# Reordered context products in the front projection stage, and a new SBUF placement and split schedule for the first group of FFN down-projection activations

A Trainium2 kernel in raw Bass, reviewed for correctness before it was run.

## The reference

~~~python
import jax, jax.numpy as jnp
from jax import lax
import numpy as np
D_MODEL = 2048
BATCH = 1
SEQ = 512
DEPTH = 1
GRID_W = 64
CTX_LEN = 256
MLA_HEADS = 6
MLA_NOPE = 128
MLA_ROPE = 64
MLA_V = 128
MLA_Q_LORA = 512
MLA_KV_LORA = 256
ML_HEADS = 4
ML_DH = 192
ML_CHUNK = 64
ML_CONV = 3
NA_HEADS = 4
NA_DH = 128
NA_KR = 8
NA_KC = 16
D_FF = 256 * ((8 * D_MODEL // 3 + 255) // 256)
FFN_CONV = 3
ROPE_BASE = 10000.0
EPS = 1e-6
Q_BLOCK = 128
N_MOD = 6
MLA_W = MLA_HEADS * MLA_V
ML_W = ML_HEADS * ML_DH
NA_W = NA_HEADS * NA_DH
D_MIX = MLA_W + ML_W + NA_W
IN_SIZES = (MLA_Q_LORA, MLA_KV_LORA, MLA_ROPE, ML_W, ML_W, ML_W, ML_W, 2 * ML_HEADS, 2 * ML_HEADS, NA_W, NA_W, NA_W)
D_IN = sum(IN_SIZES)
IN_OFFSETS = tuple(sum(IN_SIZES[:i + 1]) for i in range(len(IN_SIZES) - 1))
kernel_name = 'hybrid_mla_mlstm_natten_convffn_dit'
def rmsnorm(x, g):
    xf = x.astype(jnp.float32)
    y = xf * lax.rsqrt(jnp.mean(xf * xf, axis=-1, keepdims=True) + EPS)
    return (y * g.astype(jnp.float32)).astype(x.dtype)
def dwconv(x, w, b):
    k = w.shape[0]
    pad = k // 2
    y = lax.conv_general_dilated(x, w[:, None, :].astype(x.dtype), (1,), [(pad, pad)],
                                 dimension_numbers=('NWC', 'WIO', 'NWC'), feature_group_count=x.shape[-1])
    return y + b
def axial_rope(n_tokens, dim):
    t = jnp.arange(n_tokens)
    row = (t // GRID_W).astype(jnp.float32)
    col = (t % GRID_W).astype(jnp.float32)
    n_freq = dim // 4
    inv = ROPE_BASE ** (-jnp.arange(n_freq, dtype=jnp.float32) / n_freq)
    ang = jnp.concatenate([row[:, None] * inv, col[:, None] * inv], axis=-1)
    return jnp.cos(ang), jnp.sin(ang)
def apply_rope(x, cos, sin):
    xp = x.astype(jnp.float32).reshape(x.shape[:-1] + (x.shape[-1] // 2, 2))
    x1, x2 = xp[..., 0], xp[..., 1]
    y = jnp.stack([x1 * cos - x2 * sin, x1 * sin + x2 * cos], axis=-1)
    return y.reshape(x.shape).astype(x.dtype)
def ada_mod(cond, w, b):
    return jnp.split(jax.nn.silu(cond) @ w + b, N_MOD, axis=-1)
def block_attention(q, k, v, scale):
    B, S, H, dq = q.shape
    dv = v.shape[-1]
    nb = S // Q_BLOCK
    qb = jnp.moveaxis(q.reshape(B, nb, Q_BLOCK, H, dq), 1, 0)
    def attend(qi):
        s = jnp.einsum('bqhd,bkhd->bhqk', qi, k).astype(jnp.float32) * scale
        p = jax.nn.softmax(s, axis=-1).astype(v.dtype)
        return jnp.einsum('bhqk,bkhd->bqhd', p, v)
    o = lax.map(attend, qb)
    return jnp.moveaxis(o, 0, 1).reshape(B, S, H * dv)
def mla_qkv(q_lat_in, kv_lat_in, k_rope_in, q_norm, kv_norm, w_uq, w_uk, w_uv, rope):
    B, S, _ = q_lat_in.shape
    q = (rmsnorm(q_lat_in, q_norm) @ w_uq).reshape(B, S, MLA_HEADS, MLA_NOPE + MLA_ROPE)
    c_kv = rmsnorm(kv_lat_in, kv_norm)
    k_nope = (c_kv @ w_uk).reshape(B, S, MLA_HEADS, MLA_NOPE)
    v = (c_kv @ w_uv).reshape(B, S, MLA_HEADS, MLA_V)
    q_nope, q_rope = q[..., :MLA_NOPE], q[..., MLA_NOPE:]
    k_rope = k_rope_in
    if rope is not None:
        cos, sin = rope
        q_rope = apply_rope(q_rope, cos[:, None, :], sin[:, None, :])
        k_rope = apply_rope(k_rope, cos, sin)
    k_rope = jnp.broadcast_to(k_rope[:, :, None, :], (B, S, MLA_HEADS, MLA_ROPE))
    return (jnp.concatenate([q_nope, q_rope], axis=-1), jnp.concatenate([k_nope, k_rope], axis=-1), v)
def mlstm_prepare(q_in, k_in, v_in, o_in, i_in, f_in, conv_w, conv_b, i_bias, f_bias):
    B, S, _ = q_in.shape
    qk = jax.nn.silu(dwconv(jnp.concatenate([q_in, k_in], axis=-1), conv_w, conv_b))
    def heads(a):
        return a.reshape(B, S, ML_HEADS, ML_DH).transpose(0, 2, 1, 3).astype(jnp.float32)
    def gates(a, bias):
        return (a.reshape(B, S, 2, ML_HEADS) + bias).astype(jnp.float32).transpose(2, 0, 3, 1)
    q = heads(qk[..., :ML_W])
    k = heads(qk[..., ML_W:]) * (ML_DH ** -0.5)
    v = heads(v_in)
    log_i = gates(i_in, i_bias)
    log_f = jax.nn.log_sigmoid(gates(f_in, f_bias))
    o = jax.nn.sigmoid(o_in)
    return q, k, v, log_i, log_f, o
def mlstm_scan(q, k, v, log_i, log_f, state):
    B, H, S, d = q.shape
    L = ML_CHUNK
    nc = S // L
    def chunks(a):
        return jnp.moveaxis(a.reshape((B, H, nc, L) + a.shape[3:]), 2, 0)
    lower = jnp.tril(jnp.ones((L, L), dtype=bool))
    def step(carry, inp):
        C, n, m = carry
        qc, kc, vc, li, lf = inp
        b = jnp.cumsum(lf, axis=-1)
        dmat = jnp.where(lower, b[..., :, None] - b[..., None, :] + li[..., None, :], -jnp.inf)
        g = b + m[..., None]
        m_t = jnp.maximum(g, dmat.max(axis=-1))
        w_loc = jnp.exp(dmat - m_t[..., None])
        w_st = jnp.exp(g - m_t)
        a = jnp.einsum('bhtd,bhsd->bhts', qc, kc) * w_loc
        num = w_st[..., None] * jnp.einsum('bhvd,bhtd->bhtv', C, qc) + jnp.einsum('bhts,bhsv->bhtv', a, vc)
        den = w_st * jnp.einsum('bhd,bhtd->bht', n, qc) + a.sum(axis=-1)
        h = num / jnp.maximum(jnp.abs(den), jnp.exp(-m_t))[..., None]
        b_end = b[..., -1]
        e_log = b_end[..., None] - b + li
        m_new = jnp.maximum(b_end + m, e_log.max(axis=-1))
        decay = jnp.exp(b_end + m - m_new)
        e = jnp.exp(e_log - m_new[..., None])
        C_new = decay[..., None, None] * C + jnp.einsum('bhs,bhsv,bhsd->bhvd', e, vc, kc)
        n_new = decay[..., None] * n + jnp.einsum('bhs,bhsd->bhd', e, kc)
        return (C_new, n_new, m_new), h
    state, h = lax.scan(step, state, (chunks(q), chunks(k), chunks(v), chunks(log_i), chunks(log_f)))
    return state, jnp.moveaxis(h, 0, 2).reshape(B, H, S, d)
def mlstm_bidirectional(ctx_in, lat_in):
    qc, kc, vc, lic, lfc, oc = ctx_in
    ql, kl, vl, lil, lfl, ol = lat_in
    B, H, _, d = ql.shape
    h_ctx = jnp.zeros_like(qc)
    h_lat = jnp.zeros_like(ql)
    for direction in range(2):
        if direction == 1:
            flip = lambda a: jnp.flip(a, axis=2)
        else:
            flip = lambda a: a
        init = (jnp.zeros((B, H, d, d), jnp.float32), jnp.zeros((B, H, d), jnp.float32), jnp.zeros((B, H), jnp.float32))
        st_ctx, hc = mlstm_scan(flip(qc), flip(kc), flip(vc), flip(lic[direction]), flip(lfc[direction]), init)
        _, hl = mlstm_scan(flip(ql), flip(kl), flip(vl), flip(lil[direction]), flip(lfl[direction]), st_ctx)
        h_ctx = h_ctx + flip(hc)
        h_lat = h_lat + flip(hl)
    def merge(h, o):
        return (h.transpose(0, 2, 1, 3).reshape(o.shape) * o).astype(o.dtype)
    return merge(h_ctx, oc), merge(h_lat, ol)
def neighbourhood_attention(q, k, v, k_ctx, v_ctx, rpb):
    B, S, H, d = q.shape
    rows = S // GRID_W
    kr = min(NA_KR, rows)
    kc = NA_KC
    scale = d ** -0.5
    qg = q.reshape(B, rows, GRID_W, H, d)
    kg = k.reshape(B, rows, GRID_W, H, d)
    vg = v.reshape(B, rows, GRID_W, H, d)
    cols = jnp.arange(GRID_W)
    col_idx = jnp.clip(cols - kc // 2, 0, GRID_W - kc)[:, None] + jnp.arange(kc)[None, :]
    dc = col_idx - cols[:, None] + (NA_KC - 1)
    n_loc = kr * kc
    def one_row(r):
        r0 = jnp.clip(r - kr // 2, 0, rows - kr)
        kn = lax.dynamic_slice_in_dim(kg, r0, kr, axis=1)[:, :, col_idx]
        vn = lax.dynamic_slice_in_dim(vg, r0, kr, axis=1)[:, :, col_idx]
        qr = lax.dynamic_index_in_dim(qg, r, axis=1, keepdims=False)
        dr = r0 + jnp.arange(kr) - r + (NA_KR - 1)
        bias = rpb[:, dr[None, :, None], dc[:, None, :]].astype(jnp.float32)
        s_loc = jnp.einsum('bqhd,brqchd->bhqrc', qr, kn).astype(jnp.float32) * scale + bias
        s_ctx = jnp.einsum('bqhd,bkhd->bhqk', qr, k_ctx).astype(jnp.float32) * scale
        s = jnp.concatenate([s_loc.reshape(B, H, GRID_W, n_loc), s_ctx], axis=-1)
        p = jax.nn.softmax(s, axis=-1).astype(v.dtype)
        p_loc = p[..., :n_loc].reshape(B, H, GRID_W, kr, kc)
        return (jnp.einsum('bhqrc,brqchd->bqhd', p_loc, vn)
                + jnp.einsum('bhqk,bkhd->bqhd', p[..., n_loc:], v_ctx))
    o = lax.map(one_row, jnp.arange(rows))
    return jnp.moveaxis(o, 0, 1).reshape(B, S, H * d)
def token_mixers(hn_ctx, hn_lat, w_in, mla_q_norm, mla_kv_norm, mla_w_uq, mla_w_uk, mla_w_uv,
                 ml_conv_w, ml_conv_b, ml_i_bias, ml_f_bias, na_rpb, w_out, rope, need_ctx_out):
    pc = jnp.split(hn_ctx @ w_in, IN_OFFSETS, axis=-1)
    pl = jnp.split(hn_lat @ w_in, IN_OFFSETS, axis=-1)
    mq_c, mk_c, mv_c = mla_qkv(pc[0], pc[1], pc[2], mla_q_norm, mla_kv_norm, mla_w_uq, mla_w_uk, mla_w_uv, None)
    mq_l, mk_l, mv_l = mla_qkv(pl[0], pl[1], pl[2], mla_q_norm, mla_kv_norm, mla_w_uq, mla_w_uk, mla_w_uv, rope)
    mla_scale = (MLA_NOPE + MLA_ROPE) ** -0.5
    mla_lat = block_attention(mq_l, jnp.concatenate([mk_c, mk_l], axis=1), jnp.concatenate([mv_c, mv_l], axis=1), mla_scale)
    ml_ctx, ml_lat = mlstm_bidirectional(
        mlstm_prepare(pc[3], pc[4], pc[5], pc[6], pc[7], pc[8], ml_conv_w, ml_conv_b, ml_i_bias, ml_f_bias),
        mlstm_prepare(pl[3], pl[4], pl[5], pl[6], pl[7], pl[8], ml_conv_w, ml_conv_b, ml_i_bias, ml_f_bias))
    def na_heads(a):
        return a.reshape(a.shape[0], a.shape[1], NA_HEADS, NA_DH)
    nq_c, nk_c, nv_c = na_heads(pc[9]), na_heads(pc[10]), na_heads(pc[11])
    na_lat = neighbourhood_attention(na_heads(pl[9]), na_heads(pl[10]), na_heads(pl[11]), nk_c, nv_c, na_rpb)
    out_lat = jnp.concatenate([mla_lat, ml_lat, na_lat], axis=-1) @ w_out
    if not need_ctx_out:
        return None, out_lat
    mla_ctx = block_attention(mq_c, mk_c, mv_c, mla_scale)
    na_ctx = block_attention(nq_c, nk_c, nv_c, NA_DH ** -0.5)
    out_ctx = jnp.concatenate([mla_ctx, ml_ctx, na_ctx], axis=-1) @ w_out
    return out_ctx, out_lat
def conv_ffn(hn, w_up, conv_w, conv_b, w_down):
    u = dwconv(hn @ w_up, conv_w, conv_b)
    gate, val = jnp.split(u, 2, axis=-1)
    return (jax.nn.silu(gate) * val) @ w_down
def setup_inputs(seed: int = 0) -> dict:
    key = jax.random.key(seed)
    ks = jax.random.split(key, 25)
    f32 = jnp.float32
    L = DEPTH
    def nrm(i, shape, scale):
        return jax.random.normal(ks[i], shape, f32) * scale
    return {
        'x': nrm(0, (BATCH, SEQ, D_MODEL), 1.0),
        'c': nrm(1, (BATCH, D_MODEL), 1.0),
        'ctx': nrm(2, (BATCH, CTX_LEN, D_MODEL), 1.0),
        'c_ctx': nrm(3, (D_MODEL,), 1.0),
        'ada_w': nrm(4, (L, D_MODEL, N_MOD * D_MODEL), 0.5 * D_MODEL ** -0.5),
        'ada_b': nrm(5, (L, N_MOD * D_MODEL), 0.02),
        'norm1_g': 1.0 + nrm(6, (L, D_MODEL), 0.02),
        'norm2_g': 1.0 + nrm(7, (L, D_MODEL), 0.02),
        'w_in': nrm(8, (L, D_MODEL, D_IN), D_MODEL ** -0.5),
        'mla_q_norm': 1.0 + nrm(9, (L, MLA_Q_LORA), 0.02),
        'mla_kv_norm': 1.0 + nrm(10, (L, MLA_KV_LORA), 0.02),
        'mla_w_uq': nrm(11, (L, MLA_Q_LORA, MLA_HEADS * (MLA_NOPE + MLA_ROPE)), MLA_Q_LORA ** -0.5),
        'mla_w_uk': nrm(12, (L, MLA_KV_LORA, MLA_HEADS * MLA_NOPE), MLA_KV_LORA ** -0.5),
        'mla_w_uv': nrm(13, (L, MLA_KV_LORA, MLA_HEADS * MLA_V), MLA_KV_LORA ** -0.5),
        'ml_conv_w': nrm(14, (L, ML_CONV, 2 * ML_W), ML_CONV ** -0.5),
        'ml_conv_b': nrm(15, (L, 2 * ML_W), 0.02),
        'ml_i_bias': nrm(16, (L, 2, ML_HEADS), 0.1),
        'ml_f_bias': jnp.linspace(3.0, 6.0, ML_HEADS, dtype=f32) + nrm(17, (L, 2, ML_HEADS), 0.1),
        'na_rpb': nrm(18, (L, NA_HEADS, 2 * NA_KR - 1, 2 * NA_KC - 1), 0.1),
        'w_out': nrm(19, (L, D_MIX, D_MODEL), D_MIX ** -0.5),
        'ffn_w_up': nrm(20, (L, D_MODEL, 2 * D_FF), D_MODEL ** -0.5),
        'ffn_conv_w': nrm(21, (L, FFN_CONV, 2 * D_FF), FFN_CONV ** -0.5),
        'ffn_conv_b': nrm(22, (L, 2 * D_FF), 0.02),
        'ffn_w_down': nrm(23, (L, D_FF, D_MODEL), D_FF ** -0.5),
        'final_norm_g': 1.0 + nrm(24, (D_MODEL,), 0.02),
    }
def reference(x, c, ctx, c_ctx, ada_w, ada_b, norm1_g, norm2_g, w_in, mla_q_norm, mla_kv_norm,
              mla_w_uq, mla_w_uk, mla_w_uv, ml_conv_w, ml_conv_b, ml_i_bias, ml_f_bias, na_rpb, w_out,
              ffn_w_up, ffn_conv_w, ffn_conv_b, ffn_w_down, final_norm_g):
    rope = axial_rope(x.shape[1], MLA_ROPE)
    h = x
    hc = ctx
    for l in range(DEPTH):
        last = l == DEPTH - 1
        sh1, sc1, g1, sh2, sc2, g2 = ada_mod(c[:, None, :], ada_w[l], ada_b[l])
        sh1c, sc1c, g1c, sh2c, sc2c, g2c = ada_mod(c_ctx[None, :], ada_w[l], ada_b[l])
        hn_lat = rmsnorm(h, norm1_g[l]) * (1.0 + sc1) + sh1
        hn_ctx = rmsnorm(hc, norm1_g[l]) * (1.0 + sc1c) + sh1c
        mix_ctx, mix_lat = token_mixers(hn_ctx, hn_lat, w_in[l], mla_q_norm[l], mla_kv_norm[l], mla_w_uq[l],
                                        mla_w_uk[l], mla_w_uv[l], ml_conv_w[l], ml_conv_b[l], ml_i_bias[l],
                                        ml_f_bias[l], na_rpb[l], w_out[l], rope, not last)
        h = h + g1 * mix_lat
        h = h + g2 * conv_ffn(rmsnorm(h, norm2_g[l]) * (1.0 + sc2) + sh2,
                              ffn_w_up[l], ffn_conv_w[l], ffn_conv_b[l], ffn_w_down[l])
        if not last:
            hc = hc + g1c * mix_ctx
            hc = hc + g2c * conv_ffn(rmsnorm(hc, norm2_g[l]) * (1.0 + sc2c) + sh2c,
                                     ffn_w_up[l], ffn_conv_w[l], ffn_conv_b[l], ffn_w_down[l])
    return rmsnorm(h, final_norm_g)
_drawn_inputs = setup_inputs
def setup_inputs(seed=0):
    import zlib
    import numpy as np
    out = dict(_drawn_inputs(seed))
    spreads = {}
    factors = {'ctx': 3.367,
     'ada_b': 2.983,
     'norm1_g': 8.0,
     'norm2_g': 8.0,
     'mla_q_norm': 8.0,
     'mla_kv_norm': 8.0,
     'mla_w_uq': 3.843,
     'mla_w_uk': 4.146,
     'ml_conv_w': 2.955,
     'ml_conv_b': 64.0,
     'ml_i_bias': 28.896,
     'na_rpb': 8.0,
     'ffn_conv_b': 8.0,
     'final_norm_g': 8.212}
    for name, (base, spread) in spreads.items():
        noise = np.random.default_rng([zlib.crc32(name.encode()), seed]).standard_normal(out[name].shape)
        drawn = base * np.exp(spread * noise) if base else spread * noise
        out[name] = __import__('jax').numpy.asarray(drawn.astype(out[name].dtype))
    for name, factor in factors.items():
        out[name] = (out[name] * factor).astype(out[name].dtype)
    return out
~~~

## The kernel before

This version failed with a data race:

~~~text
RaceCondition: Single-core race (core 0)
READ(f_t3_6398) without proper synchronization with prior op WRITE(f_u_raw0_0_6454) that updates f_u_first_loaded0 to 16, but this READ only waited on f_u_first_loaded0 >= 0 since its last clear or decrement (2 increments before that are not counted). The prior op is SDMA packets on SWDGE queue 0 (qPoolDynamic) engines 0,1,2,3,4,5,6,7,8,9,10,11,12,13,14,15 (#108 on engine 0).
Prior Instruction I-6810 :  PL DMACopy wait:S[f_part_done]>=275 out=[dt.float32@f_u_raw0_0_6454_set:[[512, 128], [1, 512]]] in=[dt.float32@u_spill_set:[[512, 128], [1, 512]]] queue=qPoolDynamic mode=Copy oob_is_err=True cce_op=AluOpType.bypass single_packet=False ant_dge_precooked=False  update:S[f_u_first_loaded0]+=16
Current Instruction I-11278 :  PE Matmult out=[dt.float32@f_late_ps1_set:[[512, 128], [1, 256]]] in=[dt.float32r@f_t3_6398_set+768:[[4096, 128], [1, 256]], dt.float32r@f_hi0_58_set+128:[[2048, 128], [1, 128]]] start_tensor_calc=False stop_tensor_calc=False tile_size=(128, 128) tile_position=(0, 0) 
~~~

Parts that the change does not touch are left out, as marked.

~~~python
from contextlib import ExitStack
import concourse.bass as bass
from concourse import mybir
F32 = mybir.dt.float32
F32R = mybir.dt.float32r
ACT = mybir.ActivationFunctionType
ALU = mybir.AluOpType
AX_X = mybir.AxisListType.X
P = 128
DM, SEQ, CTX = 2048, 512, 256
TOK = SEQ + CTX
KT = DM // P
GRID_W = 64
ROWS = SEQ // GRID_W
MLA_H, NOPE, ROPE, MLA_V, Q_LORA, KV_LORA = 6, 128, 64, 128, 512, 256
ML_H, ML_D = 4, 192
ML_W = ML_H * ML_D
HALF = ML_D // 2
NA_H, NA_D, NA_KR, NA_KC = 4, 128, 8, 16
NA_W = NA_H * NA_D
DFF = 256 * ((8 * DM // 3 + 255) // 256)
FT = DFF // P
GROUPS = 4
GT = FT // GROUPS
MLA_SCALE = float(NOPE + ROPE) ** -0.5
NA_SCALE = float(NA_D) ** -0.5
ML_SCALE = float(ML_D) ** -0.5
EPS = 1e-6
NEG = -1e30
QT = SEQ // P
KEYT = TOK // P
RPB_W = 128
RPB_C0 = GRID_W - 1 - (NA_KC - 1)
NA_QC, NA_WC = GRID_W // QT, 2 * NA_KC
NA_LOC = ROWS * NA_WC
NA_KEYS = NA_LOC + CTX
NA_FROM = (0, 8, 24, 32)
NA_KIND = (0, 1, 1, 2)
NA_EXT = NA_WC + 16
NA_ROWS = 2 * ROWS * (NA_H - 1) + ROWS
OFF = [0]
for _n in (Q_LORA, KV_LORA, ROPE, ML_W, ML_W, ML_W, ML_W, 2 * ML_H, 2 * ML_H, NA_W, NA_W, NA_W):
    OFF.append(OFF[-1] + _n)
O_QL, O_KV, O_KR, O_MQ, O_MK, O_MV, O_MO, O_I, O_F, O_NQ, O_NK, O_NV = OFF[:-1]
def _tiles(at, width):
    return [at + P * n for n in range(width // P)]
BOTH = _tiles(O_KV, KV_LORA) + [None] + _tiles(O_NK, NA_W) + _tiles(O_MK, ML_W) + _tiles(O_MV, ML_W) + _tiles(O_NV, NA_W)
LAT = _tiles(O_QL, Q_LORA) + _tiles(O_MQ, ML_W) + _tiles(O_MO, ML_W) + _tiles(O_NQ, NA_W)
IN_TILES = BOTH + LAT
NB, NI = len(BOTH), len(IN_TILES)
NFB = 4
FIRST = BOTH[:NFB] + LAT[:1]
LATER = BOTH[NFB:] + LAT[1:]
CONV = _tiles(O_MQ, ML_W) + _tiles(O_MK, ML_W)
VALS = _tiles(O_MV, ML_W) + _tiles(O_NV, NA_W)
V_COLS = P * len(VALS)
# ... lines 57 to 64 left out
KINDS = [kind_of(col) for col in LATER]
CONVS = [u for u, kind in enumerate(KINDS) if kind == "conv"]
VU = [u for u, kind in enumerate(KINDS) if kind == "value"]
def row_of(col):
    return P * IN_TILES.index(col)
R_KR = P * IN_TILES.index(None)
R_GATE = R_KR + ROPE
# ... lines 72 to 82 left out
GROUND = 210688
RING_F = 98304
T_W0 = 48768
T_X = 142976
QG_AT = 139264
SUMS_AT = 137216
def build_program(nc, A, out):
    outer = ExitStack()
    with outer:
        def sb(name, shape, dt=F32, ctx=outer):
            return ctx.enter_context(nc.sbuf_tensor(name, shape, dt))
        def ps(name, shape, ctx):
            return ctx.enter_context(nc.psum_tensor(name, shape, F32))
        def sem(name):
            return outer.enter_context(nc.semaphore(name))
        proj = nc.dram_tensor("proj", [NI * P, TOK], F32, kind="Internal").ap()
        mix = nc.dram_tensor("mix", [DM, SEQ], F32, kind="Internal").ap()
        vtok = nc.dram_tensor("vtok", [TOK, V_COLS], F32, kind="Internal").ap()
# ... lines 101 to 125 left out
        def front_sem(name):
            spent.append(front.enter_context(nc.semaphore(name)))
# ... lines 128 to 131 left out
def stage_front(nc, A, sb, ps, sem, pool_sem, proj, vtok, ones, eps, mod, bias_ada, g1col, g2col, gfcol, sc_ffn, lat):
    HB = KT // 2
    RING = 6
    NF = NFB + 1
    ORDER = (0, 2, 1, 3, 4)
    ends = []
    with ExitStack() as ctx:
# ... lines 139 to 215 left out
        REST = NI - NF
        PAIRS = REST // 2
        MID = (NB - NFB) // 2
# ... lines 219 to 227 left out
        with nc.Block() as block:
# ... lines 229 to 293 left out
            def split_hi(act, u, s, i):
                act.wait_ge(w_ld[s], 16 * (i + 1))
                if positive(u - 1):
                    act.wait_ge(mm_ok, u - 1)
                nc.scalar.activation(w_hi[s][:, :, :], raw[s][:, :, :], ACT.Copy).then_inc(hi_ok, 1)
            def store(act, e, slot, row, width):
                act.wait_ge(ev_ok, e + 1)
# ... lines 301 to 305 left out
            def context_low(act, u):
                if width_of(u) == TOK:
                    s, slot = u % 2, (u + NF) % 2
                    act.wait_ge(mm_ok, u + 1)
                    act.wait_ge(*slot_free[u + NF])
                    nc.scalar.activation(st[slot][:, SEQ:TOK], pt[s][:, TOK:1024], ACT.Copy).then_inc(low_ok, 1)
            def take(act, u):
                s, slot, w = u % 2, (u + NF) % 2, width_of(u)
# ... lines 314 to 351 left out
            def first_out(act, e, n):
# ... lines 353 to 359 left out
                if n < 2:
                    nc.scalar.activation(t[:, :], pt[n][:, 0:TOK], ACT.Copy).then_inc(ev_ok, 1)
                elif n < NFB:
                    nc.scalar.activation(t[:, 0:SEQ], px[:, n - 2, :], ACT.Copy).then_inc(half_ok, 1)
                    nc.scalar.activation(t[:, SEQ:TOK], pt[n - 2][:, TOK:1024], ACT.Copy).then_inc(ev_ok, 1)
                    act.wait_ge(half_ok, n - 1)
                else:
# ... lines 367 to 369 left out
            def _(act):
# ... lines 371 to 386 left out
                for j in range(KT):
# ... lines 388 to 395 left out
                    act.wait_ge(fl, 2 * (j + 1))
                    nc.scalar.activation(hn_hi[:, j, :], x32(j), ACT.Copy).then_inc(hh, 1)
                split_hi(act, 0, 0, 0)
                act.wait_ge(tr, KT)
# ... lines 400 to 428 left out
            def split_lo(dve, u, s):
                dve.wait_ge(hi_ok, u + 1)
                if positive(u - 1):
                    dve.wait_ge(mm_ok, u - 1)
                nc.vector.tensor_tensor(w_lo[s][:, :, :], raw[s][:, :, :], w_hi[s][:, :, :].bitcast(F32),
                                        ALU.subtract).then_inc(lo_ok, 1)
            def ada_step(dve, k, g):
# ... lines 436 to 445 left out
            def _(dve):
# ... lines 447 to 462 left out
                for j in range(KT):
# ... lines 464 to 473 left out
                    dve.wait_ge(xn, j + 1)
                    for n, (a, b) in enumerate(((0, SEQ), (SEQ, TOK))):
                        nc.vector.tensor_scalar(x32(j, a, b), x32(j, a, b), scl[:, j, n:n + 1], mod[:, j, n:n + 1],
                                                ALU.mult, ALU.add).then_inc(fl, 1)
# ... lines 478 to 485 left out
                    dve.wait_ge(fl, 2 * (j + 1))
                    nc.vector.tensor_tensor(hn_lo[:, j, :], x32(j), hn_hi[:, j, :].bitcast(F32),
                                            ALU.subtract).then_inc(hl, 1)
                split_lo(dve, 0, 0)
                dve.wait_ge(pro_mm, KT)
                taps = 0
                def context(u):
                    if width_of(u) == TOK:
                        s, slot = u % 2, (u + NF) % 2
                        dve.wait_ge(low_ok, u + 1)
                        nc.vector.tensor_tensor(pt[s][:, SEQ:TOK], pt[s][:, SEQ:TOK], st[slot][:, SEQ:TOK], ALU.add).then_inc(ctx_ok, 1)
                def outer_taps(u):
                    nonlocal taps
# ... lines 499 to 503 left out
                    for w in (0, 2):
                        for n, (a, b) in enumerate(spans):
                            to, frm = (slice(a + 1, b), slice(a, b - 1)) if w == 0 else (slice(a, b - 1), slice(a + 1, b))
                            y = st[slot][:, to]
                            ins = nc.vector.scalar_tensor_tensor(y, pt[s][:, frm], cw[:, c, w:w + 1], y, ALU.mult, ALU.add)
                            if w == 2 and n == len(spans) - 1:
                                ins.then_inc(ps_ok[s], 1)
# ... lines 511 to 533 left out
                    at = slice(r * KT // 2, (r + 1) * KT // 2)
                    nc.vector.tensor_tensor(
                        mod[:, 2 * KT:6 * KT, 0].rearrange("p (g m) -> p g m", g=4)[:, :, at],
                        px[:, 2:4, :].rearrange("p b (m g w) -> p g (b m) w", m=4, g=4)[:, :, :, 0],
                        bias_ada[:, 2 * KT:6 * KT].rearrange("p (g m) -> p g m", g=4)[:, :, at], ALU.add).then_inc(mod_ok, 1)
                dve.wait_ge(mod_ok, 2)
                nc.vector.scalar_tensor_tensor(sc_ffn[:, :], mod[:, 4 * KT:5 * KT, 0], 1.0, g2col[:, :], ALU.add,
                                               ALU.mult).then_inc(mod_ok, 1)
                dve.wait_ge(lat["sq_ok"], 1)
                for k in range(1, Q_LORA // P):
                    if k >= 2:
                        dve.wait_ge(lat["qs_ok"], k - 1)
                    nc.vector.tensor_tensor(lat["sums"][:, 0:SEQ], lat["ql"][:, 0, :] if k == 1 else lat["sums"][:, 0:SEQ],
                                            lat["ql"][:, k, :], ALU.add).then_inc(lat["qs_ok"], 1)
            def product(pe, i, s, both):
                u = 2 * i + s
                pe.wait_ge(lo_ok, u + 1)
                if isinstance(u, int) and u < 2:
                    pe.wait_ge(ev_ok, 2 * (u + 1))
                else:
                    pe.wait_ge(ps_ok[s], i)
                halves = pt[s][:, SEQ:1024].rearrange("p (a t) -> p a t", a=2)
                for k in range(KT):
                    for n, (w, x) in enumerate(((w_hi, hn_hi), (w_hi, hn_lo), (w_lo, hn_hi))):
                        flags = dict(start=(k == 0 and n == 0), stop=(k == KT - 1 and n == 2))
                        mm = nc.tensor.matmul(pt[s][:, 0:SEQ], w[s][:, k, :], x[:, k, 0:SEQ], **flags)
                        if both and n == 0:
                            mm = nc.tensor.matmul(halves, w[s][:, k, :], hn[:, :, k, SEQ:TOK], start=(k == 0), stop=False,
                                                  skip_group_check=True)
                        if both and n == 2:
                            mm = nc.tensor.matmul(pt[s][:, SEQ:TOK], w[s][:, k, :], x[:, k, SEQ:TOK], start=False,
                                                  stop=(k == KT - 1), skip_group_check=True)
                mm.then_inc(mm_ok, 1)
            def first_products(pe, k, part):
                pe.wait_ge(hl, k + 1)
                pe.wait_ge(wfl, k + 1)
                if k == 0:
                    pe.wait_ge(rt, 2)
                for e, t in tuple(enumerate(ORDER))[part]:
                    lat = pt[t][:, 0:SEQ] if t < 2 else px[:, t - 2, :]
                    for n, (w, x) in enumerate(((wf_hi, hn_hi), (wf_hi, hn_lo), (wf_lo, hn_hi))):
                        flags = dict(start=(k == 0 and n == 0), stop=(k == KT - 1 and n == 2))
                        mm = nc.tensor.matmul(lat, w[:, k % 3, t, :], x[:, k, 0:SEQ], **flags)
                        if t < NFB:
                            c = pt[t][:, SEQ:TOK] if t < 2 else pt[t - 2][:, TOK:1024]
                            flags["start"] = flags["start"] and t < 2
                            mm = nc.tensor.matmul(c, w[:, k % 3, t, :], x[:, k, SEQ:TOK], skip_group_check=True, **flags)
                    if k == KT - 1 and e < NF - 1:
                        mm.then_inc(pro_t, 1)
                if e == NF - 1:
                    mm.then_inc(pro_mm, 1)
            def ada_block(pe, j):
                if j >= 1:
                    pe.wait_ge(row_ok, j)
                    pe.wait_ge(md, 3 * j)
                for h in range(2):
                    b = 2 * j + h
                    pe.wait_ge(blk_ld[b % RING], 16 * (b // RING + 1))
                    for r in range(HB):
                        n = HB * h + r
                        q = 32 * (n % 4)
                        mm = nc.tensor.matmul(px[q:q + 32, 3, 0:2 * P], cs[:, n, :], ring[:, b % RING, r * 2 * P:(r + 1) * 2 * P],
                                              start=(n < 4), stop=(n >= KT - 4), skip_group_check=True)
                    mm.then_inc(ada_mm, 1)
            def ada_column(pe, j):
                pe.wait_ge(row_ok, j + 1)
                for n in range(2):
                    at = 2 * P + 4 * (j % 2) + 2 * n
                    mm = nc.tensor.matmul(px[:, 3, at:at + 2], st[j % 2][:, n * P:(n + 1) * P], pick2[:, :], start=True,
                                          stop=True, skip_group_check=True)
                mm.then_inc(tr, 1)
            @block.tensor
            def _(pe):
# ... lines 607 to 649 left out
                vals(MID - 1, 1)
                product(pe, MID, 1, False)
                vals(MID, 0)
                with pe.Fori(MID + 1, KT + 1) as i:
                    product(pe, i, 0, False)
                    product(pe, i, 1, False)
                def ada_rows(r):
                    pe.wait_ge(ada_ok, 4 * KT)
# ... lines 658 to 660 left out
                    for n in range(2):
                        for g in range(4):
                            a = r * 1024 + n * 512
                            mm = nc.tensor.matmul(px[32 * g:32 * g + 32, n, :], ones[:, 0:32], acc[g][:, a:a + 512],
                                                  start=True, stop=True, skip_group_check=True)
                    mm.then_inc(sums, 1)
                def ada_turn(r):
# ... lines 668 to 674 left out
                ada_rows(0)
                product(pe, KT + 1, 0, False)
                ada_turn(0)
                ada_rows(1)
                product(pe, KT + 1, 1, False)
                ada_turn(1)
                product(pe, KT + 2, 0, False)
                product(pe, KT + 2, 1, False)
    return ends
SM_AT = 58368
ML_AT = 99840
RING_AT = ML_AT + 81920
WORK_AT = 47360
ARENA = 203776
NSM_AT = 80128
LOADED = (MLA_H * MLA_V + ML_W) // P
LOW_EARLY = 6
SLOTS_R = 5
ORDER_R = (4, 5, 0, 1, 2, 3)
def stage_mix(nc, A, sb, ps, sem, proj, vtok, mix, ones, eps, front, spent, ends, lat, early):
    rrow = nc.dram_tensor("rrow", [2 * ML_H, KEYT, SEQ], F32, kind="Internal").ap()
# ... lines 696 to 717 left out
def stage_mla(nc, A, arena, ps, sem, proj, ones, eps, ident, rqs, rows_st, front, spent, ends, ml, lat):
# ... lines 719 to 721 left out
    QK, KK = Q_LORA // P, KV_LORA // P
    HD = NOPE + ROPE
    PAIR = MLA_H // 2
# ... lines 725 to 742 left out
    R = arena.at("l_r_rows", [36, KEYT, SEQ], 178816)
# ... lines 744 to 779 left out
    JOBS = [("qn", h) for h in range(MLA_H)] + [("qr", i) for i in range(PAIR)] + \
# ... lines 781 to 1022 left out
def stage_heads(nc, A, arena, ps, sem, proj, vtok, mix, ident, ones, rqs, rows_st, mla, ml, na, early):
    with ExitStack() as ctx:
# ... lines 1025 to 1053 left out
        with nc.Block() as block:
# ... lines 1055 to 1160 left out
            def _(act):
# ... lines 1162 to 1178 left out
                def after(u):
                    if u == 10:
                        act.wait_ge(early["w_ld"], 16)
                        nc.scalar.activation(w_hi[:, :, :], w_raw[:, :, :], ACT.Copy).then_inc(early["hi_ok"], 1)
                    if u >= 11:
                        for k in range(3 * (u - 11), min(3 * (u - 11) + 3, LOADED)):
# ... lines 1185 to 1192 left out
def softmax(nc, arena, at, sem, tag, heads, score, v, scale, ident, lag, s_ps, t_ps, o_ps):
    D = P
    UNITS = heads * QT
# ... lines 1196 to 1218 left out
    def tensor(pe, drain):
        SHARE = ((0, 1), (2,), (3, 4), (5,))
# ... lines 1221 to 1308 left out
def windows(nc, arena, at, sem, na, ident, s_ps, t_ps, o_ps):
    D, LAG = P, 3
    UNITS = NA_H * QT
    KT_N = NA_KEYS // P
    LOC_T = NA_LOC // P
# ... lines 1314 to 1440 left out
def mlstm(nc, arena, sem, ml, banks, ident):
    ORDER = ORDER_R
    UNITS = ML_H * KEYT
    SLOTS = SLOTS_R
    AHEAD = 3
# ... lines 1446 to 1453 left out
    HALF_BANK = SEQ // 2
# ... lines 1455 to 1564 left out
    def vector(dve):
        def products(n):
# ... lines 1567 to 1569 left out
            if st >= QT:
                both = ring[s][:, :].rearrange("p (d t) -> p d t", d=2)
                nc.vector.scalar_tensor_tensor(both, s_ps[n % 2].unsqueeze(1).to_broadcast([P, 2, SEQ]), ML_SCALE,
                                               both, ALU.mult, ALU.mult).then_inc(a_ok, 1)
                return
            w1, w0 = lat_widths(st)
# ... lines 1576 to 1611 left out
    def tensor(pe):
        def values(n):
# ... lines 1614 to 1616 left out
            for d in (1, 0):
                for t, at in blocks(st, d):
                    if i == 0 and h >= 1 and t % 2 == 0:
                        pe.wait_ge(pt_ok if d else hs_ok, QT * (h - 1) + t + 2)
                    mm = nc.tensor.matmul(acc(d, t), ring[s][:, at * P:(at + 1) * P], v[:, st, h, :], start=(i == 0 and t % 2 == 0),
                                          stop=(i == KEYT - 1), skip_group_check=True)
            mm.then_inc(v_ok, 1)
        for n in range(UNITS):
# ... lines 1625 to 1635 left out
def stage_tail(nc, A, out, ground, ps, sem, ones, eps, mod, sc_ffn, gfcol, early):
    PLAIN = 4
    PAIRS = FT - PLAIN
    HK = KT // 2
    D0 = KT + 2 * PLAIN
    ud = nc.dram_tensor("u_spill", [FT, P, SEQ], F32, kind="Internal").ap()
    hd = nc.dram_tensor("h_spill", [P, KT, SEQ], F32, kind="Internal").ap()
    with ExitStack() as ctx:
        conv = ground.at("f_conv", [P, 2 * FT, 4], 0)
        warm = ground.at("f_root_warm", [P, 1], 1408)
        c = [ground.at(f"f_c{n}", [P, SEQ], 1536 + 2048 * n) for n in range(2)]
        y = [ground.at("f_gate", [P, SEQ], 5632), ground.at("f_val", [P, SEQ], 7680)]
        u_full = [ground.at(f"f_u{n}", [P, SEQ], 9728 + 4096 * n) for n in range(2)]
        t_hi = [ground.at(f"f_t_hi{n}", [P, HK, SEQ // 2], 15872 + 16384 * n, F32R) for n in range(2)]
        t_lo = [ground.at(f"f_t_lo{n}", [P, HK, SEQ // 2], 24064 + 16384 * n, F32R) for n in range(2)]
        first_hi = [ground.at(f"f_first_hi{n}", [P, KT, P], 15872 + 16384 * n, F32R) for n in range(2)]
        first_lo = [ground.at(f"f_first_lo{n}", [P, KT, P], 24064 + 16384 * n, F32R) for n in range(2)]
        raw = [early["raw"], ground.at("f_raw1", [P, KT, P], 73344)]
        w_hi = [early["w_hi"], ground.at("f_hi1", [P, KT, P], 81536, F32R)]
        w_lo = [early["w_lo"], ground.at("f_lo1", [P, KT, P], 89728, F32R)]
        h = ground.at("h", [P, KT, SEQ], 97920)
        t3 = ground.at("f_t3", [P, HK, SEQ], 97920, F32R)
        raws = [raw, [ground.at(f"f_raw{2 + n}", [P, KT, P], 114304 + 8192 * n) for n in range(2)]]
        t4 = [ground.at(f"f_t4_{n}", [P, w, SEQ // 2], at) for n, (w, at) in enumerate(((2, 11776), (2, 208512), (4, 138880)))]
        S_buf = [ground.at(f"f_s{n}", [P, HK, P], 130688 + 4096 * n) for n in range(3)]
        down_hi = ground.at("f_down_hi", [P, GT, P], 130688, F32R)
        down_lo = ground.at("f_down_lo", [P, GT, P], 136320, F32R)
        x_hi, x_lo, x_raw = early["x_hi"], early["x_lo"], early["x_raw"]
        h_low = ground.at("h_down", [P, KT, SEQ], 15872)
        u_at = [[97920 + 4096 * j for j in range(8)] + [159360 + 4096 * j for j in range(3)],
                [142976 + 4096 * j for j in range(4)] + [175744 + 4096 * j for j in range(7)]]
        u_hi, u_lo, u_raw = ([[ground.at(f"f_u_{n}{b}_{j}", [P, SEQ], at + skip, kind) for j, at in enumerate(u_at[b])] for b in range(2)]
                             for n, skip, kind in (("hi", 0, F32R), ("lo", 2048, F32R), ("raw", 2048, F32)))
        ssum = c[0]
        shd = ground.at("f_shift_step", [P, HK], 1440)
        rstd = ssum[:, :]
        sq = [y[0][:, :], y[1][:, :]]
        pt = [ps(f"f_ps{s}", [P, SEQ], ctx) for s in range(2)]
        pb = [ps(f"f_late_ps{s}", [P, SEQ], ctx) for s in range(2)]
        pf = [ps(f"f_first_ps{s}", [P, SEQ], ctx) for s in range(2)]
        pn = [ps(f"f_pn{n}", [P, SEQ], ctx) for n in range(2)]
        x_ld = [sem(f"o_x_loaded{n}") for n in range(2)]
        mh_ok, ml_ok = early["mh_ok"], early["ml_ok"]
        conv_ld = sem("f_conv_loaded")
        sq_ok = sem("f_square_done")
        acc = sem("f_sum_step")
        ss_ok = sem("f_sum_ready")
        rt = sem("f_root_done")
        rs = sem("f_rstd_done")
        xn = sem("f_x_normed")
        hh = sem("f_hn_hi_done")
# ... lines 1687 to 1720 left out
        HALF_T = SEQ // 2
        EARLY, LATE = slice(0, HALF_T), slice(HALF_T, SEQ)
        SUM_AT = 4
        def item(n):
            k, at = n % KT, EARLY if n < KT else LATE
            return k, at, h[:, k, at]
        bank = [[pt[0], pt[1], pb[0]], [pb[1], pf[0], pf[1]]]
        SLOT = (0, 1, 2, 3, 0, 1, 2)
        FIRST_ORDER, ORDER = (0, 1, 2, 3, 4, 5, 6), (3, 0, 1, 2, 4, 5, 6)
# ... lines 1730 to 1768 left out
        with nc.Block() as block:
# ... lines 1770 to 1870 left out
            def split_hi(act, t, s, i, kt):
                act.wait_ge(w_ld[s], 16 * (i + 1))
                if positive(t - 1):
                    act.wait_ge(mm_ok, t - 1)
                nc.scalar.activation(w_hi[s][:, 0:kt, :], raw[s][:, 0:kt, :], ACT.Copy).then_inc(hi_ok, 1)
            def square(act, t, n, m, s):
                act.wait_ge(ev_ok, t + 1)
# ... lines 1878 to 1889 left out
            def block_high(act, i, q, par, r):
# ... lines 1891 to 1898 left out
                else:
                    act.wait_ge(mm_ok, D0 - 1 + q // 2)
                nc.scalar.activation(slot_of(w_hi, q), source(par, q), ACT.Copy).then_inc(bh_ok, 1)
            def part_copy(act, i, q, par):
                act.wait_ge(pq_ok, 7 * i + q + 1)
# ... lines 1904 to 1918 left out
            def gate(act, done):
                act.wait_ge(*done)
                nc.scalar.activation(y[0][:, :], y[0][:, :], ACT.Silu).then_inc(gate_ok, 1)
            def u_high(act, g, j):
                if g == 0:
                    act.wait_ge(u_first[j // 4], 16 * min(4, GT - j // 4 * 4))
# ... lines 1925 to 1949 left out
            def middle(act, n, s):
                t = F0 + 2 * n + s
                act.wait_ge(mm_ok, t + 1)
                if n >= 1:
                    act.wait_ge(u_ok, n)
                nc.scalar.activation(y[s][:, :], (pt if n else pf)[s][:, :], ACT.Identity, bias=conv[:, 2 * n + s, 3:4],
                                     scale=conv[:, 2 * n + s, 1:2]).then_inc(mid_ok, 1)
            @block.scalar
            def _(act):
# ... lines 1959 to 1987 left out
                act.wait_ge(mm_ok, KT - 1)
                nc.scalar.activation(w_hi[0][:, :, :], raw[0][:, :, :], ACT.Copy).then_inc(hi_ok, 1)
                act.wait_ge(mm_ok, F0)
                for n in range(KT, 2 * KT):
                    high(act, n)
                    if n == KT + HK:
                        act.wait_ge(w_ld[1], 16 * (KT // 2 + 2))
                        nc.scalar.activation(w_hi[1][:, :, :], raw[1][:, :, :], ACT.Copy).then_inc(hi_ok, 1)
                act.wait_ge(conv_ld, 16)
                middle(act, 0, 0)
# ... lines 1998 to 2029 left out
                block_high(act, 0, 4, 0, 0)
                part_copy(act, 0, 1, 0)
                block_high(act, 0, 5, 0, 0)
                part_copy(act, 0, 2, 0)
                block_high(act, 0, 6, 0, 0)
                def opening(i, par, r):
                    part_copy(act, i, 0, par)
                    block_high(act, i, 4, par, r)
                    part_copy(act, i, 1, par)
                    block_high(act, i, 5, par, r)
                    part_copy(act, i, 2, par)
                    block_high(act, i, 6, par, r)
                def closing(i, par, r):
                    last = isinstance(i, int) and i == PAIRS - 1
                    if not last:
                        for q in (3, 0, 1):
                            block_high(act, i + 1, q, 1 - par, r + par)
                    else:
                        act.wait_ge(w_ld[0], 16 * (D0 // 2 + 1))
                        act.wait_ge(bl_ok, 7 * PAIRS)
                        nc.scalar.activation(down_hi[:, :, :], raw[0][:, 0:GT, :], ACT.Copy).then_inc(hi_ok, 1)
                        for j in range(GT):
                            u_high(act, 0, j)
                    block_middle(act, i, 0)
                    part_copy(act, i, 6, par)
                    if not last:
                        block_high(act, i + 1, 2, 1 - par, r + par)
                    block_middle(act, i, 1)
                    gate(act, (cv_ok, 2 * i + 1))
                def turn(i, par, r):
                    if not (isinstance(i, int) and i == 0):
                        opening(i, par, r)
                    closing(i, par, r)
                turns(act, turn)
                act.wait_ge(pq_ok, 7 * PAIRS)
                split_hi(act, D0 + 1, 1, D0 // 2, GT)
                for g in range(GROUPS):
                    final = g == GROUPS - 1
                    t = D0 + KT * g
                    i = t // 2
                    def down_pair(m):
                        if not (g == 0 and isinstance(m, int) and m == 0):
                            split_hi(act, t + 2 * m + 1, 1, i + m, GT)
                        if final:
                            square(act, t + 2 * m, KT + 3 + 2 * m, 2 * m, 0)
                        split_hi(act, t + 2 * m + 2, 0, i + m + 1, GT)
                        if final:
                            square(act, t + 2 * m + 1, KT + 4 + 2 * m, 2 * m + 1, 1)
                    if final:
# ... lines 2079 to 2081 left out
                    else:
                        for m in range(KT // 2):
                            down_pair(m)
                            if m >= 1:
                                for j in range(2 * m - 2, min(2 * m, GT)):
                                    u_high(act, g + 1, j)
                split_hi(act, t + KT - 1, 1, i + KT // 2 - 1, GT)
                nc.scalar.activation(warm[:, :], eps[:, :], ACT.Sqrt)
# ... lines 2090 to 2095 left out
            def split_lo(dve, t, s, kt):
                dve.wait_ge(hi_ok, t + 1)
                if positive(t - 1):
                    dve.wait_ge(mm_ok, t - 1)
                nc.vector.tensor_tensor(w_lo[s][:, 0:kt, :], raw[s][:, 0:kt, :], w_hi[s][:, 0:kt, :].bitcast(F32),
                                        ALU.subtract).then_inc(lo_ok, 1)
            def split_lo_into(dve, t, to, frm, high):
                dve.wait_ge(hi_ok, t)
                nc.vector.tensor_tensor(to[:, :, :], frm[:, :, :], high[:, :, :].bitcast(F32), ALU.subtract).then_inc(lo_ok, 1)
            def outer(dve, n, s):
                t = F0 + 2 * n + s
                src = (pt if n else pf)[s]
                dve.wait_ge(mid_ok, 2 * n + s + 1)
                nc.vector.scalar_tensor_tensor(y[s][:, 1:SEQ], src[:, 0:SEQ - 1], conv[:, 2 * n + s, 0:1], y[s][:, 1:SEQ],
# ... lines 2110 to 2122 left out
            def times(dve, n, par, stores, done):
# ... lines 2124 to 2127 left out
                nc.vector.tensor_tensor(u_full[par][:, :], y[0][:, :], y[1][:, :], ALU.mult).then_inc(u_ok, 1)
            def u_low(dve, g, j):
                dve.wait_ge(uh_ok, GT * g + j + 1)
                nc.vector.tensor_tensor(u_lo[g % 2][j][:, :], u_raw[g % 2][j][:, :], u_hi[g % 2][j][:, :].bitcast(F32), ALU.subtract
# ... lines 2132 to 2165 left out
            def block_low(dve, i, q, par):
                dve.wait_ge(bh_ok, split_by(i, q))
                nc.vector.tensor_tensor(slot_of(w_lo, q), source(par, q), slot_of(w_hi, q).bitcast(F32), ALU.subtract).then_inc(bl_ok, 1)
            def part_add(dve, i, q, par):
                to, at, frm, copied = {3: (0, EARLY, 1, 1), 4: (1, LATE, 0, 2), 5: (0, LATE, 2, 3)}[q]
# ... lines 2171 to 2207 left out
            def _(dve):
# ... lines 2209 to 2266 left out
                low(2 * KT - 1)
                split_lo_into(dve, F0 + 3, w_lo[0], raw[0], w_hi[0])
                outer(dve, 0, 0)
                outer(dve, 0, 1)
                split_lo_into(dve, F0 + 4, w_lo[1], raw[1], w_hi[1])
                times(dve, 0, 0, 0, (ev_ok, F0 + 2))
                for k in range(HK):
# ... lines 2274 to 2313 left out
                block_low(dve, 0, 5, 0)
                block_low(dve, 0, 6, 0)
                for q in (4, 1):
                    block_sum(dve, 1, q, 1, 0)
                def opening(i, par, r):
                    last = isinstance(i, int) and i == PAIRS - 1
                    block_low(dve, i, 4, par)
                    if not last:
                        block_sum(dve, i + 1, 4, 1 - par, r + par)
                    block_low(dve, i, 5, par)
                    if not last:
                        block_sum(dve, i + 1, 1, 1 - par, r + par)
                    block_low(dve, i, 6, par)
                def closing(i, par, r):
                    last = isinstance(i, int) and i == PAIRS - 1
                    part_add(dve, i, 3, par)
                    if not last:
                        block_low(dve, i + 1, 3, 1 - par)
                        block_sum(dve, i + 1, 2, 1 - par, r + par)
                    else:
                        split_lo_into(dve, D0 + 1, down_lo, raw[0][:, 0:GT, :], down_hi)
                    part_add(dve, i, 4, par)
                    if not last:
                        block_low(dve, i + 1, 0, 1 - par)
                    else:
                        for j in range(4):
                            u_low(dve, 0, j)
                    part_add(dve, i, 5, par)
                    if not last:
                        block_low(dve, i + 1, 1, 1 - par)
                    else:
                        for j in range(4, GT):
                            u_low(dve, 0, j)
                    block_outer(dve, i, 0)
                    if not last:
                        block_low(dve, i + 1, 2, 1 - par)
                        block_sum(dve, i + 1, 5, 1 - par, r + par)
                    block_outer(dve, i, 1)
                    times(dve, i + PLAIN, par, r + PLAIN // 2, (cv_ok, 2 * i + 2))
                def turn(i, par, r):
                    if not (isinstance(i, int) and i == 0):
                        opening(i, par, r)
                    closing(i, par, r)
                turns(dve, turn)
                split_lo(dve, D0 + 1, 1, GT)
                for g in range(GROUPS):
                    final = g == GROUPS - 1
                    t = D0 + KT * g
                    def down(m):
                        if not (g == 0 and isinstance(m, int) and m == 0):
                            split_lo(dve, t + 2 * m + 1, 1, GT)
                        add(dve, t + 2 * m, 2 * m, 0, 5)
                        if final:
                            add_square(dve, KT + 3 + 2 * m, KT + 2 + 2 * m, 0)
                        split_lo(dve, t + 2 * m + 2, 0, GT)
                        add(dve, t + 2 * m + 1, 2 * m + 1, 1, 5)
                        if final:
                            add_square(dve, KT + 4 + 2 * m, KT + 3 + 2 * m, 1)
                    if final:
# ... lines 2373 to 2380 left out
                    else:
                        for m in range(KT // 2):
# ... lines 2383 to 2385 left out
                            if m >= 1:
                                for j in range(2 * m - 2, min(2 * m, GT)):
                                    u_low(dve, g + 1, j)
                def scaled(n):
                    k, at = item(n)[0:2]
# ... lines 2391 to 2398 left out
                for n in range(2 * KT):
# ... lines 2400 to 2409 left out
                    scaled(n)
            def product(pe, t, s, ks, v_hi, v_lo, first=False, free=None, tiles=None, loaded=None):
                pe.wait_ge(lo_ok, t + 1)
                if free:
                    pe.wait_ge(*free)
                elif positive(t - 1):
                    pe.wait_ge(ev_ok, t - 1)
                a, b = tiles or (w_hi[s], w_lo[s])
                for k in ks:
                    if first and k < LOADED:
                        pe.wait_ge(ml_ok, k + 1)
                    if loaded and k in loaded:
                        pe.wait_ge(*loaded[k])
                    for n, (m, v) in enumerate(((a, v_hi), (a, v_lo), (b, v_hi))):
                        mm = nc.tensor.matmul(pt[s][:, :], m[:, k, :], v(k, slice(0, SEQ)), start=(k == 0 and n == 0),
                                              stop=(k == len(ks) - 1 and n == 2))
                mm.then_inc(mm_ok, 1)
            def product_low_last(pe, t, ks, v_hi, v_lo, free):
# ... lines 2428 to 2430 left out
                for k in ks:
                    for n, v in enumerate((v_hi, v_lo)):
                        nc.tensor.matmul(pt[0][:, :], w_hi[0][:, k, :], v(k, at), start=(k == 0 and n == 0), stop=False)
                pe.wait_ge(lo_ok, t + 1)
                for k in ks:
                    mm = nc.tensor.matmul(pt[0][:, :], w_lo[0][:, k, :], v_hi(k, at), start=False, stop=(k == len(ks) - 1))
                mm.then_inc(mm_ok, 1)
            def half_products(pe, t, ks, v_hi, v_lo, sums):
                def one(s, at, to, done, mid=None):
                    for k in ks:
                        if mid and k == SUM_AT:
                            mid()
                        for n, (w, v) in enumerate(((w_hi, v_hi), (w_hi, v_lo), (w_lo, v_hi))):
                            mm = nc.tensor.matmul(to[s][:, 0:HALF_T], w[s][:, k, :], v(k, at), start=(k == 0 and n == 0),
                                                  stop=(k == len(ks) - 1 and n == 2))
                    mm.then_inc(done, 1)
                for s in range(2):
                    pe.wait_ge(lo_ok, t + s + 1)
                    pe.wait_ge(ev_ok, t + s - 1)
                    one(s, EARLY, pt, half_ok)
                one(0, LATE, pb, mm_ok, sums)
                one(1, LATE, pb, mm_ok)
            def part(pe, i, q, par):
# ... lines 2454 to 2468 left out
                else:
                    pe.wait_ge(ra_ok, 4 * i + {2: 1, 4: 3, 5: 2}[q])
                a, b = slot_of(w_hi, q), slot_of(w_lo, q)
                for k in range(HK):
                    high, low = form(q, k)
# ... lines 2474 to 2600 left out
def kernel(**inputs):
# ... lines 2602 to 2606 left out
    A = {n: nc.dram_tensor(f"in_{n}", v.shape, mybir.dt.from_np(v.dtype), kind="ExternalInput").ap()
         for n, v in arrays.items()}
    out = nc.dram_tensor("out_T", (DM, SEQ), F32, kind="ExternalOutput").ap()
# ... lines 2610 to 2613 left out
~~~

## The change

In the front stage, tiles that also need context tokens now collect the low-weight context product in one pass at the end, accumulating into the same PSUM columns. In the tail, the eight leading activation tiles of down-projection group 0 move onto the storage of the first two operand sums of the seven-product scheme, which fall free early in the last pair. Address 97920 is thereby left to `t3` and then to `h`, and the separate `h_down` buffer goes away. The ACT and DVE high/low splits of those tiles are spread over the last pair in the order in which the tiles can arrive.

~~~diff
--- before.py
+++ after.py
@@ -551,19 +551,26 @@
                 if isinstance(u, int) and u < 2:
                     pe.wait_ge(ev_ok, 2 * (u + 1))
                 else:
                     pe.wait_ge(ps_ok[s], i)
-                halves = pt[s][:, SEQ:1024].rearrange("p (a t) -> p a t", a=2)
-                for k in range(KT):
-                    for n, (w, x) in enumerate(((w_hi, hn_hi), (w_hi, hn_lo), (w_lo, hn_hi))):
-                        flags = dict(start=(k == 0 and n == 0), stop=(k == KT - 1 and n == 2))
-                        mm = nc.tensor.matmul(pt[s][:, 0:SEQ], w[s][:, k, :], x[:, k, 0:SEQ], **flags)
-                        if both and n == 0:
-                            mm = nc.tensor.matmul(halves, w[s][:, k, :], hn[:, :, k, SEQ:TOK], start=(k == 0), stop=False,
-                                                  skip_group_check=True)
-                        if both and n == 2:
-                            mm = nc.tensor.matmul(pt[s][:, SEQ:TOK], w[s][:, k, :], x[:, k, SEQ:TOK], start=False,
-                                                  stop=(k == KT - 1), skip_group_check=True)
+                trio = ((w_hi, hn_hi), (w_hi, hn_lo), (w_lo, hn_hi))
+                if not both:
+                    for k in range(KT):
+                        for n, (w, x) in enumerate(trio):
+                            mm = nc.tensor.matmul(pt[s][:, 0:SEQ], w[s][:, k, :], x[:, k, 0:SEQ], start=(k == 0 and n == 0),
+                                                  stop=(k == KT - 1 and n == 2))
+                else:
+                    halves = pt[s][:, SEQ:1024].rearrange("p (a t) -> p a t", a=2)
+                    for k in range(KT):
+                        for n, (w, x) in enumerate(trio):
+                            nc.tensor.matmul(pt[s][:, 0:SEQ], w[s][:, k, :], x[:, k, 0:SEQ], start=(k == 0 and n == 0),
+                                             stop=(k == KT - 1 and n == 2))
+                            if n == 0:
+                                nc.tensor.matmul(halves, w[s][:, k, :], hn[:, :, k, SEQ:TOK], start=(k == 0), stop=False,
+                                                 skip_group_check=True)
+                    for k in range(KT):
+                        mm = nc.tensor.matmul(pt[s][:, SEQ:TOK], w_lo[s][:, k, :], hn_hi[:, k, SEQ:TOK], start=False,
+                                              stop=(k == KT - 1), skip_group_check=True)
                 mm.then_inc(mm_ok, 1)
             def first_products(pe, k, part):
                 pe.wait_ge(hl, k + 1)
                 pe.wait_ge(wfl, k + 1)
@@ -1660,10 +1667,9 @@
         S_buf = [ground.at(f"f_s{n}", [P, HK, P], 130688 + 4096 * n) for n in range(3)]
         down_hi = ground.at("f_down_hi", [P, GT, P], 130688, F32R)
         down_lo = ground.at("f_down_lo", [P, GT, P], 136320, F32R)
         x_hi, x_lo, x_raw = early["x_hi"], early["x_lo"], early["x_raw"]
-        h_low = ground.at("h_down", [P, KT, SEQ], 15872)
-        u_at = [[97920 + 4096 * j for j in range(8)] + [159360 + 4096 * j for j in range(3)],
+        u_at = [[15872 + 4096 * j for j in range(8)] + [159360 + 4096 * j for j in range(3)],
                 [142976 + 4096 * j for j in range(4)] + [175744 + 4096 * j for j in range(7)]]
         u_hi, u_lo, u_raw = ([[ground.at(f"f_u_{n}{b}_{j}", [P, SEQ], at + skip, kind) for j, at in enumerate(u_at[b])] for b in range(2)]
                              for n, skip, kind in (("hi", 0, F32R), ("lo", 2048, F32R), ("raw", 2048, F32)))
         ssum = c[0]
@@ -2047,14 +2053,17 @@
                     else:
                         act.wait_ge(w_ld[0], 16 * (D0 // 2 + 1))
                         act.wait_ge(bl_ok, 7 * PAIRS)
                         nc.scalar.activation(down_hi[:, :, :], raw[0][:, 0:GT, :], ACT.Copy).then_inc(hi_ok, 1)
-                        for j in range(GT):
+                        for j in range(8):
                             u_high(act, 0, j)
                     block_middle(act, i, 0)
                     part_copy(act, i, 6, par)
                     if not last:
                         block_high(act, i + 1, 2, 1 - par, r + par)
+                    else:
+                        for j in range(8, GT):
+                            u_high(act, 0, j)
                     block_middle(act, i, 1)
                     gate(act, (cv_ok, 2 * i + 1))
                 def turn(i, par, r):
                     if not (isinstance(i, int) and i == 0):
@@ -2331,24 +2340,26 @@
                         block_low(dve, i + 1, 3, 1 - par)
                         block_sum(dve, i + 1, 2, 1 - par, r + par)
                     else:
                         split_lo_into(dve, D0 + 1, down_lo, raw[0][:, 0:GT, :], down_hi)
+                        for j in range(4):
+                            u_low(dve, 0, j)
                     part_add(dve, i, 4, par)
                     if not last:
                         block_low(dve, i + 1, 0, 1 - par)
                     else:
-                        for j in range(4):
+                        for j in range(4, 8):
                             u_low(dve, 0, j)
                     part_add(dve, i, 5, par)
                     if not last:
                         block_low(dve, i + 1, 1, 1 - par)
-                    else:
-                        for j in range(4, GT):
-                            u_low(dve, 0, j)
                     block_outer(dve, i, 0)
                     if not last:
                         block_low(dve, i + 1, 2, 1 - par)
                         block_sum(dve, i + 1, 5, 1 - par, r + par)
+                    else:
+                        for j in range(8, GT):
+                            u_low(dve, 0, j)
                     block_outer(dve, i, 1)
                     times(dve, i + PLAIN, par, r + PLAIN // 2, (cv_ok, 2 * i + 2))
                 def turn(i, par, r):
                     if not (isinstance(i, int) and i == 0):
~~~

## The check

The check is the build for the chip, then a run in the instruction-level simulator with its race detector on. The run must end, and the outputs must be finite and agree with the reference within bounds. The ways it can end:

A. it passes
B. a data race: two accesses to the same memory (SBUF, PSUM or DRAM) that nothing orders, a PSUM bank conflict among them
C. a semaphore race: a wait that different increments can meet, or an increment or clear that is not ordered with a wait and can change what the wait sees
D. deadlock or hang: instructions wait on each other for ever, whether the build finds the cycle, the simulator stops, or the run times out
E. NaN or inf turns up in an output or on the way
F. wrong values: finite, but they differ from the reference by more than the check allows
G. a read of memory that was never written or still holds another tile's data, or an access out of bounds
H. the build refuses the kernel: no space, an operand or instruction that the hardware rules do not allow, or a check of the builder such as low-precision accumulation
I. the chip stops the program with an error

## The review, before the run

**Reported race and the new addresses (highest risk).** `DFF` is 5632, so `FT` is 44, `PAIRS` is 40 and part completions run to 280. The failing load waited for `f_part_done` >= 275 = 7*39+2, meaning parts 0 and 1 of the last pair were done. The racing read was `t3` at k=1 with weight slot 0. Given `SLOT`, that is part 4, so `t3` is live until 278.

The sums follow a Winograd pattern: parts 1, 2 and 4 use T1, T2 and T3, and part 6 uses T4. T1 is `t_hi[0]`/`t_lo[0]` at 15872..32256, and T2 is `t_hi[1]`/`t_lo[1]` at 32256..48640.

New tiles 0..3 cover exactly the T1 range, which is free at 275. Tiles 4..7 cover exactly the T2 range, which is free at 276. Tiles 8..10 at 159360 lie in the second half of what appears to be `x_hi` and need part 5 (279). The known wait fits the new map exactly and did not fit the old one. The later chunk waits are not shown.

**Neighbours.** Tiles 0..7 end at 48640, below 48768. `u_full[1]` ends at 15872. Group 2 reuses the same addresses under the existing waits.

**`h` and `h_low`.** No visible line uses `h_low`, and the diff removes only its definition. The new map is sound only if the unseen reload and `add` already use `h`, with the reload waiting for `t3` (278) and for `raws[1]` to be fully split. A leftover use of `h_low` would stop the build. An early reload would race on `t3` or `raws[1]`. This place deserves the least trust.

**ACT writes to `u_hi[0]`.** `opening` runs `part_copy` 0..2, so ACT has already waited for `pq_ok` 276. `u_high` then waits on `u_first[j // 4]` at 64, 64 and 48. Both orderings cover the PE reads of T1 and T2.

**Deadlock.**
- DVE `u_low` 0..3 now precedes `part_add` 4. It needs only ACT `u_high` 0..3, which needs 275 and `down_hi`, and `down_hi` needs `bl_ok` 280 from the finished `opening`.
- `u_low` 4..7 follows `part_add` 4 and needs `u_high` 7, which ACT issues before `block_middle(i, 0)`.
- Parts 2, 4 and 5 wait for `ra_ok` 4i+1, 4i+3 and 4i+2. These match the copies in `opening`.
- ACT does tiles 8..10 after `part_copy` 6. DVE takes them after `block_outer(i, 0)`, which needs `block_middle(i, 0)`, issued earlier on ACT. Only then do both engines reach the second half of the pair. No cycle appears.

**Counts.** `uh_ok` still rises 8+3 = 11 in index order. `u_low` runs 4+4+3 = 11, so thresholds `GT * g + j + 1` hold. `hi_ok` and `lo_ok` around `down_hi`/`down_lo` are unchanged.

**In-place split.** `u_lo` overwrites `u_raw` only after `uh_ok`, so ACT has finished reading.

**Front stage.** `halves` opens its bank with `start=(k == 0)` and covers all 512 columns. The trailing `w_lo` by `hn_hi` pass uses `start=False` on columns 512..767, whose written bits are set, so it adds. This agrees with the accumulation rule in the Trainium skill, "PSUM — Partial Sum Buffer". The latent group lies in the other bank, so neither start clears the other. Every product of the old loop appears exactly once. In both branches `mm` is the last matmul, so `mm_ok` fires after the whole product and the releases of `w_lo` and `pt` hold.

**Shapes, dtypes, numerics.** Operand slices are unchanged. Only the fp32 accumulation order of one context term changes. No unwritten memory becomes readable in the code shown.

Chances: A 70%, B 14%, C 2%, D 2%, E 1%, F 3%, G 2%, H 5%, I 1%.

Forecast: A.

## The result

The version passed the check. It also gave the right result on a Trainium2 chip.

## Why

**What the earlier failure pins down.** The report names a load into `f_u_raw0_0` that waited only for `f_part_done` >= 275, and a PE read of `f_t3` that nothing ordered against it. `DFF` is 5632, so `FT` is 44 and `PAIRS` is 40. `part_copy` waits for `7 * i + q + 1`, so 275 is 7*39+2: two parts of the last pair are done.

The racing read is `f_t3` at element 768, bytes 100992 to 102016, with weights from `f_hi0` at element 128. That is taken as slot 0; `slot_of` is left out. `SLOT` gives slot 0 to parts 0 and 4, and part 0 is already covered by 275, so the reader is part 4. Old tile 0 kept its raw half at 99968 to 102016, inside `t3` (97920 to 114304).

**Why the new addresses hold.** Tiles 0..3 now fill 15872 to 32256, exactly `t_hi[0]` and `t_lo[0]`. Tiles 4..7 fill 32256 to 48640, exactly `t_hi[1]` and `t_lo[1]`. No `t3` byte is left under a group 0 tile. The load waits are not in the diff, so the same 275 now guards other bytes. The race detector accepted it, so the last readers of `t_hi[0]` and `t_lo[0]` are ordered before the loads over them. `form(q, k)`, which says which part reads which sum, is left out.

The old map also lay on all of `h` (97920 to 130688). The new version built with `h_low` removed, so no executed line needs that name. Whether the old map would next have failed on `h` or on `raws[1]` was not run.

**ACT and DVE on the moved tiles.** In the last pair `opening` runs `part_copy` 0, 1 and 2, so ACT has passed 276 before any `u_high`. `u_high` then waits for `u_first[j // 4]` at 64, 64 and 48, the whole chunk each time. `u_low` overwrites the raw half only after `dve.wait_ge(uh_ok, GT * g + j + 1)`. Running `u_high(0, j)` out of index order on ACT would have made that count stand for the wrong tile; ACT's new pieces 0..7 and 8..10 keep the order and total 11, as do DVE's 0..3, 4..7 and 8..10.

**Progress.** On ACT the last `closing` is `down_hi`, `u_high` 0..7, `block_middle` 0, `part_copy` 6, `u_high` 8..10, `block_middle` 1, `gate`. On DVE it is `part_add` 3, the `down_lo` split, `u_low` 0..3, `part_add` 4, `u_low` 4..7, `part_add` 5, `block_outer` 0, `u_low` 8..10, `block_outer` 1, `times`.

Each `u_low` group needs `u_high` calls that stand on ACT ahead of the `block_middle` matching the next `block_outer` on DVE. Before `u_high` 8, `part_copy` 6 has waited for 280, so no PE part is still owed at that point. A DVE `u_low(0, 8)` placed before `part_add` 5 could have closed a cycle if `block_middle` 0 needs that add; that line is left out and the variant was not run.

**Front stage.** `halves` starts its bank once with `start=(k == 0)` over 512 columns. The trailing pass uses `start=False` on columns 512 to 767, which already hold the high products, so it adds. A `start=(k == 0)` there would have cleared the bits and lost those sums, by the rule in the Trainium skill, "PSUM — Partial Sum Buffer"; not run. `mm` in the context branch is bound only in the trailing loop, so `mm_ok` marks the true end.

**Not settled.** The waits of chunks 1 and 2, the reload of `h` and the group 2 reload are left out. The pass shows that they suffice, not by which line.

## On a chip

The simulator does not show what written-bit state an earlier kernel left in PSUM, and the Trainium skill's page "PSUM — Partial Sum Buffer" says those bits persist between kernels. In the reordered product both banks open with a `start` matmul at k = 0, so that product does not depend on that state. The stated chip run gave the right result, but nothing shown says how many runs that was.

## The review in hindsight

The forecast was right. The deciding step was reading 275 as 7*39+2 and laying the new tiles over the sums: "The known wait fits the new map exactly and did not fit the old one." The front stage analysis also held, since it checked bank, start flag and last matmul separately.

Two supports were firmer in wording than in code. "Winograd pattern" assigns sums to parts, yet `form(q, k)` is left out. "These match the copies in `opening`" speaks of `ra_ok`, whose increments are left out; only the wait values are printed. The pass is consistent with both but does not prove either. The `h` reload was marked as the least trusted place, which was fair, because its wait cannot be read.

## What to carry to other kernels

When a race report gives a semaphore threshold, turn it into the work it covers and compare that with the last reader and the last writer of every buffer sharing the destination's bytes. A change of address can repair a race without touching a wait, if the new bytes fall free by that threshold; compute both ranges to the byte. When matmuls that accumulate together in one PSUM bank are reordered, check that in each quadrant they write only the first issued has `start`, and that the completion increment still sits on the last.
